# A change to a kernel

A Trainium2 kernel in Tile. Each change is traced through the code before it is run; then its result is given, and at the end why.

## The inputs

From the reference program:

~~~python
D_MODEL = 1024
BATCH = 1
SEQ = 1024
DEPTH = 1
GDN_HEADS = 4
GDN_HEAD_DIM = 128
GDN_WIDTH = GDN_HEADS * GDN_HEAD_DIM
CONV_WIDTH = 4
CHUNK = 64
SWA_HEADS = 8
SWA_HEAD_DIM = 64
SWA_WIDTH = SWA_HEADS * SWA_HEAD_DIM
DILATED_PATTERNS = ((128, 1), (512, 4), (2048, 16))
NUM_BUCKETS = 32
MAX_DISTANCE = 2048
MIX_WIDTH = GDN_WIDTH + SWA_WIDTH
IN_SIZES = (GDN_WIDTH, GDN_WIDTH, GDN_WIDTH, GDN_WIDTH, GDN_HEADS, GDN_HEADS,
            SWA_WIDTH, SWA_WIDTH, SWA_WIDTH)
IN_COLS = sum(IN_SIZES)
D_FF = ((-(-8 * D_MODEL // 3)) + 255) // 256 * 256
RMS_EPS = 1e-6
DEPTH_2 = 2
GRID_W = 64
CTX_LEN = 256
HEAD_DIM = 64
RWKV_HEADS = 6
GQA_Q_HEADS = 6
GQA_KV_HEADS = 2
GQA_REP = GQA_Q_HEADS // GQA_KV_HEADS
NA_HEADS = 4
RWKV_W = RWKV_HEADS * HEAD_DIM
GQA_W = GQA_Q_HEADS * HEAD_DIM
GQA_KV_W = GQA_KV_HEADS * HEAD_DIM
NA_W = NA_HEADS * HEAD_DIM
D_MIX = RWKV_W + GQA_W + NA_W
DECAY_RANK = 32
ICLR_RANK = 32
D_IN = sum(_SPLIT_SIZES)
Q_BLOCK = 128
NA_WIN_ROWS = 8
def setup_inputs(seed=0):
    out = dict(first_inputs(seed))
    for name, value in second_inputs(seed + 1).items():
        if name != "x":
            out[name + "_2"] = value
    return out
def setup_inputs(seed=0):
    import zlib
    import numpy as np
    out = dict(_drawn_inputs(seed))
    spreads = {}
    factors = {'ctx_2': 8.0,
     'c_ctx_2': 5.988,
     'b_mod_2': 8.0,
     'decay_w2_2': 8.0,
     'iclr_a0_2': 3.223,
     'iclr_a2_2': 2.901,
     'rwkv_k_k_2': 28.338,
     'rwkv_k_a_2': 8.0,
     'rwkv_gn_g_2': 8.0,
     'rwkv_gn_b_2': 64.0,
     'gqa_q_norm_2': 8.0,
     'gqa_k_norm_2': 8.0,
     'na_rpb_2': 64.0,
     'ln_b_2': 4.155}
    for name, (base, spread) in spreads.items():
        noise = np.random.default_rng([zlib.crc32(name.encode()), seed]).standard_normal(out[name].shape)
        drawn = base * np.exp(spread * noise) if base else spread * noise
        out[name] = __import__('jax').numpy.asarray(drawn.astype(out[name].dtype))
    for name, factor in factors.items():
        out[name] = (out[name] * factor).astype(out[name].dtype)
    return out
~~~

## The kernel

This version passes the check below. Parts that the changes do not touch are left out, as marked.

~~~python
import math
from contextlib import ExitStack
import numpy as np
import concourse.bass as bass
import concourse.tile as tile
import concourse.bacc as bacc
from concourse.bass_utils import run_bass_kernel_spmd
from concourse import mybir
F32 = mybir.dt.float32
F32R = mybir.dt.float32r
BF16 = mybir.dt.bfloat16
AF = mybir.ActivationFunctionType
ALU = mybir.AluOpType
AX = mybir.AxisListType
PSUM = bass.MemoryType.PSUM
DRAM = bass.MemoryType.DRAM
NEG = -1.0e30
FULL = [[(b, 0, 512)] for b in range(8)]
DENSE = {"mm": FULL[0] + FULL[1], "a": FULL[2] + FULL[3], "r": FULL[4] + FULL[5] + FULL[6]}
FINISH = {"mm": FULL[0] + FULL[1] + FULL[5] + FULL[7], "r": FULL[6] + FULL[2] + FULL[3]}
WOUT = {"mm": FULL[0] + FULL[1] + FULL[2] + FULL[3], "r": FULL[4] + FULL[5] + FULL[6]}
ATT = {"a": FULL[2], "t": FULL[3], "pv": FULL[4]}
PROJ = {**ATT, "mm": FULL[0] + FULL[1], "r": FULL[5] + FULL[6] + FULL[7]}
FIRST = {**ATT, "mm": FULL[0], "r": FULL[0], "o": FULL[1], "g": FULL[5], "h": [(6, 0, 256), (6, 256, 512)],
         "s": FULL[7]}
SECOND = {**ATT, "f": FULL[2] + FULL[3] + FULL[4], "mm": FULL[0] + FULL[1], "h": [(5, 0, 256), (6, 0, 256), (5, 256, 512), (6, 0, 256)], "z": [(6, 256, 384), (6, 384, 512)],
          "s": [(7, 0, 128), (7, 128, 256)], "py": [(7, 256, 512)]}
class Consts:
    def __init__(self):
        self.parts, self.pos, self.n = [], {}, 0
    def add(self, name, a):
        a = np.asarray(a, np.float32).reshape(128, -1)
        self.pos[name] = (self.n, a.shape[1])
        self.parts.append(a)
        self.n += a.shape[1]
    def array(self):
        return np.ascontiguousarray(np.concatenate(self.parts, axis=1))
def shape_constants():
# ... lines 39 to 44 left out
    for d in range(2):
        r, q = (j, t) if d == 0 else (t, j)
        M = (r > q) & (r // 32 == q // 32) & (r // 16 != q // 16)
# ... lines 48 to 62 left out
class K:
    def __init__(self, tc, cst_ap, pos, pool, ps, dp):
        self.tc, self.nc, self.pos, self.cpool, self.ps, self.dp = tc, tc.nc, pos, pool, ps, dp
        n = cst_ap.shape[1]
        self.cst = pool.tile([128, n], F32, name="cst")
        self.nc.sync.dma_start(self.cst, cst_ap)
        self.neghalf = pool.tile([128, 1], F32, name="neghalf")
        self.nc.gpsimd.memset(self.neghalf, -0.5)
        self.ones = pool.tile([128, 64], F32, name="ones")
        self.nc.gpsimd.memset(self.ones, 1.0)
        self.zero = pool.tile([128, 1], F32, name="zero")
# ... lines 74 to 76 left out
        self.banks = [ps.tile([128, 512], F32, name=f"bank{i}") for i in range(8)]
    def c(self, name):
        o, n = self.pos[name]
        return self.cst[:, o:o + n]
    @property
    def ident(self):
        return self.c("ident")
    def bank(self, shape, tag):
        places = self.places[tag]
        i = self.turn.get(tag, 0)
        self.turn[tag] = i + 1
        b, c0, c1 = places[i % len(places)]
        n = math.prod(shape[1:])
        assert n <= c1 - c0, (shape, tag)
        v = self.banks[b][:shape[0], c0:c0 + n]
        if len(shape) > 2:
            names = " ".join(f"a{j}" for j in range(1, len(shape)))
            v = v.rearrange(f"p ({names}) -> p {names}", **{f"a{j}": shape[j] for j in range(1, len(shape))})
        return v
    def clear(self, tag):
        for b, c0, c1 in self.places[tag]:
            self.nc.vector.memset(self.banks[b][:, c0:c1], 0.0)
    def copy(self, out, in_, scale=None):
        self.flip ^= 1
        if self.flip:
            if scale is None:
                self.nc.scalar.copy(out, in_)
            else:
                self.nc.scalar.activation(out, in_, AF.Copy, scale=scale)
        elif scale is None:
            self.nc.vector.tensor_copy(out, in_)
        else:
            self.nc.vector.tensor_scalar(out, in_, scale, None, ALU.mult)
    def rsqrt(self, out, in_, scale, eps):
        nc = self.nc
        nc.gpsimd.tensor_scalar(out, in_, float(scale), float(eps), ALU.mult, ALU.add)
        nh = self.neghalf
        for _ in range(len(out.shape) - 2):
            nh = nh.unsqueeze(2)
        nc.gpsimd.tensor_tensor(out, out, nh.to_broadcast(list(out.shape)), ALU.pow)
    def flip64(self, out, in_, so, si):
        nc = self.nc
        if so.start == 0:
            nc.tensor.transpose(out[so], in_[si], self.ident[si, si])
        else:
            nc.tensor.matmul(out[so], lhsT=in_[si], rhs=self.ident[si, si], start=True, stop=True)
    def split(self, hi, lo, raw, eng=None):
        self.nc.scalar.copy(hi, raw)
        (eng or self.nc.gpsimd).tensor_tensor(lo, raw, hi.bitcast(F32), ALU.subtract)
        return hi, lo
    def stack(self, out, raw, lo):
        self.nc.scalar.copy(out, raw)
        self.nc.gpsimd.tensor_tensor(out[lo], raw[lo], out[lo].bitcast(F32), ALU.subtract)
class Halves:
    def __init__(self, kt=8):
        self.kt, self.parts = kt, []
    def add(self, pool, name, t0, n):
        self.parts.append((t0, n, [pool.tile([128, self.kt, n], F32R, name=f"{name}{i}") for i in range(2)]))
    def at(self, kk, t0, n):
        for a, m, pair in self.parts:
            if a <= t0 and t0 + n <= a + m:
                return [t[:, kk, t0 - a:t0 - a + n] for t in pair]
class Dense:
    def __init__(self, k, pools, rpool, width=256, raws=1):
        self.k, self.pools, self.rpool, self.width, self.raws, self.turn = k, pools, rpool, width, raws, 0
    def load(self, segs, kt=8, width=None, pool=None):
# ... lines 143 to 148 left out
        hi = pool.tile([128, kt, width], F32R, tag=f"whi{i}", name="whi", bufs=1)
        lo = pool.tile([128, kt, width], F32R, tag=f"wlo{i}", name="wlo", bufs=1)
        for ap, c0 in segs:
            n = ap.shape[1]
            rw = min(128, width) if kt == 8 else width // 2
            for a in range(0, n, rw):
                m = min(rw, n - a)
                raw = self.rpool.tile([128, kt, rw], F32, tag="wraw", name="wraw", bufs=self.raws)[:, :, :m]
# ... lines 157 to 160 left out
    def product(self, p, lhs, rhs):
        nc = self.k.nc
        n = len(lhs)
        for kk in range(n):
            (lh, ll), (rh, rl) = lhs[kk], rhs[kk]
            nc.tensor.matmul(p, lhsT=lh, rhs=rh, start=kk == 0, stop=False)
            nc.tensor.matmul(p, lhsT=lh, rhs=rl, start=False, stop=False)
            nc.tensor.matmul(p, lhsT=ll, rhs=rh, start=False, stop=kk == n - 1)
    def chan(self, w, c0, hT, toks, evict, tag="mm"):
        kt = hT.kt
        for t0, n in toks:
            p = self.k.bank([128, 512], tag)[:, :n]
            self.product(p, [(w[0][:, i, c0:c0 + 128], w[1][:, i, c0:c0 + 128]) for i in range(kt)],
                         [hT.at(i, t0, n) for i in range(kt)])
            evict(p, t0, n)
    def tok(self, w, c0, n, hT, t0, evict=None, tag="mm", p=None):
        kt = hT.kt
        if p is None:
            p = self.k.bank([128, 512], tag)[:, :n]
        self.product(p, [hT.at(i, t0, 128) for i in range(kt)],
                     [(w[0][:, i, c0:c0 + n], w[1][:, i, c0:c0 + n]) for i in range(kt)])
        if evict is not None:
            evict(p)
def interleave(streams):
    live = [[g, n, 0.0] for g, n in streams]
    while live:
        for s in list(live):
            s[2] += s[1]
            while s[2] >= 1.0:
                s[2] -= 1.0
                try:
                    next(s[0])
                except StopIteration:
                    live.remove(s)
                    break
def row_bc(ap, n):
    return bass.AP(tensor=ap.tensor, offset=ap.offset, ap=[[0, 128], [1, n]])
def custom(ap, off, dims):
    return bass.AP(tensor=ap.tensor, offset=ap.offset + off, ap=[list(ap.ap[0])] + [list(d) for d in dims])
def tri_inverse(k, pool, At, dirs, tag, bufs=2, keep=2, copies=2, eng=None, out=None):
    nc = k.nc
    eng = eng or nc.vector
    def new(nm, shape=(128, 4, 64), bufs=bufs):
        return pool.tile(list(shape), F32, tag=tag + nm, name=tag + nm, bufs=bufs)
    def blocks(f):
        for b in range(4):
            for h in range(2):
                f(slice(h * 64, h * 64 + 64), b)
# ... lines 209 to 214 left out
    C = new("C", (128, 4, 16))
    nc.vector.tensor_reduce(C, s4, AX.X, ALU.add)
    D = k.dp.tile([8, 16, 64], F32, tag=tag + "D", name=tag + "D", bufs=4)
    nc.sync.dma_start(D.rearrange("b j x -> (b j) x"), C.rearrange("p u t -> p (u t)"))
    R = new("R", (128, 16, 4, 16), copies)
    nc.sync.dma_start(R, bass.AP(tensor=D.tensor, offset=D.offset, ap=[[1024, 8], [0, 16], [1, 1024]]))
# ... lines 221 to 241 left out
    U = new("U")
# ... lines 243 to 248 left out
    T = new("T")
# ... lines 250 to 253 left out
    X = new("X")
# ... lines 255 to 259 left out
    def quarters(f):
        for b, (s, o) in enumerate(half):
            for h in (0, 64):
                f(b, slice(h + s, h + s + 32), slice(h + o, h + o + 32), slice(s, s + 32), slice(o, o + 32))
# ... lines 264 to 266 left out
    T = new("T", (128, 4, 32))
    nc.vector.tensor_copy(T, pt)
    U = (out or pool).tile([128, 4, 64], F32, tag=tag + "F", name=tag + "F", bufs=keep)
# ... lines 270 to 273 left out
    X = new("X", (128, 4, 32))
    nc.scalar.activation(X, p, AF.Copy, scale=-1.0)
# ... lines 276 to 289 left out
class Stacked:
    def __init__(self, k, wk, width, bufs, raw):
        self.k, self.wk, self.width, self.bufs, self.raw = k, wk, width, bufs, raw
    def both(self, out, src):
        for i in range(2):
            self.k.nc.sync.dma_start(out[i * 64:i * 64 + 64], src)
    def keys(self, srcs, piece):
        self.kt = []
        for h, src in enumerate(srcs):
            n = src.shape[1]
            t = [self.wk.tile([128, self.width], F32R, tag=f"k{h}{i}", name=f"k{h}{i}", bufs=1)[:, :n] for i in "hl"]
            for a in range(0, n, piece):
                m = min(piece, n - a)
                raw = self.raw(m)
                self.both(raw, src[:, a:a + m])
                self.k.split(t[0][:, a:a + m], t[1][:, a:a + m], raw)
            self.kt.append(t)
    def query(self, srcs):
        raw = self.wk.tile([128, 2, 128], F32, tag="qraw", name="qraw", bufs=self.bufs[0])
        for h, src in enumerate(srcs):
            self.both(raw[:, h], src)
        q = self.wk.tile([128, 2, 128], F32R, tag="qst", name="qst", bufs=self.bufs[1])
        self.k.stack(q, raw, slice(64, 128))
        return q
    def score(self, q, first=0):
        return lambda h, a, n, kt=self.kt: [(q[:, h], t[:, first + a:first + a + n]) for t in kt[h]]
def attend(k, wk, jobs, width, bufs, lag, tag="S"):
# ... lines 317 to 319 left out
    def scores():
        for segs, blocks, out in jobs:
            P = []
            total = sum(n for n, _, _ in segs)
            for h in range(2):
# ... lines 325 to 327 left out
                s = wk.tile([128, width], F32, tag=tag, name="S", bufs=bufs)
                mx = wk.tile([128, 7], F32, tag="mx", name="mx", bufs=6)
# ... lines 330 to 356 left out
    def values(blocks, out, P):
# ... lines 358 to 361 left out
        last = None
        def products(t, grp):
            for i, (h, c0, V) in enumerate(grp):
                seen[h] += 1
                nc.tensor.matmul(pv[h * 64:h * 64 + 64], lhsT=V, rhs=t[:V.shape[0], i],
                                 start=seen[h] == 1, stop=seen[h] == len(blocks))
        for g0 in range(0, len(parts), size):
# ... lines 369 to 373 left out
            t = wk.tile([128, 4, 128], F32, tag="PT", name="PT", bufs=2)
# ... lines 375 to 404 left out
D = 1024
T = 1024
B_SLOTS = 5
def norm_T(k, wk, x_tiles, g, hT, t0, junk=None):
    nc = k.nc
    n = len(x_tiles)
    for x in x_tiles:
        j = junk() if junk else wk.tile([128, D], BF16, tag="junk", name="junk", bufs=1)
        ss = wk.tile([128, 1], F32, tag="ss", name="ss", bufs=4)
        nc.scalar.activation(j, x, AF.Square, accum_out=ss)
        rs = wk.tile([128, 1], F32, tag="rs", name="rs", bufs=4)
# ... lines 416 to 426 left out
TOKS = [(0, 512), (512, 512)]
def proj_swa(k, I, dn, wk, hT, B, pr):
    W = I["w_in"]
    for i, (c0, sc) in enumerate(((2056, 0.125), (2568, None), (3080, None))):
        w = dn.load([(W[:, c0 + pr * 128:c0 + pr * 128 + 128], 0)])
        o = wk.tile([128, T + 4], F32, tag="t", name="sqkv", bufs=B_SLOTS)[:, :T]
# ... lines 433 to 435 left out
    v = wk.tile([128, 8, 128], F32, tag="sv", name="sv", bufs=1)
# ... lines 437 to 442 left out
def proj_delta(k, I, dn, wk, hT, B):
    nc = k.nc
    W = I["w_in"]
    def slot(nm):
        return wk.tile([128, T + 4], F32, tag="t", name=nm, bufs=B_SLOTS)
# ... lines 448 to 457 left out
        raw = slot("raw")
# ... lines 459 to 476 left out
def proj_gate(k, I, dn, wk, hT, B):
    nc = k.nc
    W = I["w_in"]
    for i in range(4):
        w = dn.load([(W[:, 1536 + i * 128:1664 + i * 128], 0)])
        gt = wk.tile([128, T + 4], F32, tag="t", name="gt", bufs=B_SLOTS)[:, :T]
        th = wk.tile([128, T + 4], F32, tag="t", name="gth", bufs=B_SLOTS)[:, :T]
        def ev(p, t0, n):
            nc.scalar.activation(th[:, t0:t0 + n], p, AF.Tanh, scale=0.5)
            nc.vector.scalar_tensor_tensor(gt[:, t0:t0 + n], th[:, t0:t0 + n], 1.0, p, ALU.add, ALU.mult)
        dn.chan(w, 0, hT, TOKS, ev)
        nc.sync.dma_start(B.gate[:, i, :], gt)
def bias_tables(k, I, wk, B):
    nc = k.nc
    lnn = wk.tile([128, T + 4], F32, tag="t", name="lnn", bufs=B_SLOTS)[:, :T]
    nc.sync.dma_start(lnn, I["lnn"])
    for h in range(8):
        t = wk.tile([128, T], F32, tag="toep", name="toep", bufs=2)
        nc.sync.dma_start(t, I["toep"][h])
        nc.gpsimd.tensor_tensor(t, t, lnn, ALU.add)
        nc.sync.dma_start(B.bias[h], t)
def dilated(k, I, dn, wk, we, hT, B):
    nc = k.nc
    st = Stacked(k, we, T, (1, 2), lambda n: wk.tile([128, T + 4], F32, tag="t", name="kraw", bufs=B_SLOTS)[:, :n])
    def jobs():
        for pr in range(4):
# ... lines 503 to 505 left out
            for h in range(2):
                t = wk.tile([128, T], F32, tag="toep", name="toep", bufs=2)
                nc.sync.dma_start(t, B.bias[pr * 2 + h])
                tp.append(t)
            for Q in range(8):
# ... lines 511 to 514 left out
                def out(pv, pr=pr, qs=qs):
                    yo = wk.tile([128, 128], F32, tag="yo", name="yo", bufs=2)
                    k.copy(yo, pv)
                    nc.sync.dma_start(B.ydr[:, 4 + pr, qs], yo)
# ... lines 519 to 521 left out
def delta_scalars(k, I, wk, B):
    nc = k.nc
    S = B.S = {}
    sh = [128, 8, 4]
    def t32(nm):
        S[nm] = wk.tile(sh, F32, name="ds_" + nm, bufs=1)
        return S[nm]
# ... lines 529 to 535 left out
    al = wk.tile([128, 2, 4], F32, name="al", bufs=1)
    nc.sync.dma_start(al[:, 0], row_bc(I["a_log"], 4))
    nc.sync.dma_start(al[:, 1], row_bc(I["dt_bias"], 4))
    z, e, ea = t32("z"), t32("e"), wk.tile([128, 4], F32, name="ea", bufs=1)
# ... lines 540 to 559 left out
def delta_rule(k, I, wk, we, B):
    nc = k.nc
    S = B.S
    H4 = [128, 4, 128]
    state = wk.tile(H4, F32, tag="state", name="state", bufs=2)
    nc.gpsimd.memset(state, 0.0)
    def bc(ap, n):
        return ap.unsqueeze(2).to_broadcast([128, 4, n])
    def prep(b):
        P = type("P", (), {})()
        bs = slice(b * 128, b * 128 + 128)
        def t4(nm, shape=(128, 4, 128), bufs=2):
            t = (we if nm in ("src", "kb", "E", "A", "kbe") else wk).tile(list(shape), F32, tag=nm, name=nm, bufs=bufs)
            setattr(P, nm, t)
            return t
# ... lines 575 to 597 left out
        E = t4("E", (128, 4, 2, 64), 1)
# ... lines 599 to 609 left out
        A, AE = t4("A", (128, 4, 64), 1), t4("AE", (128, 4, 64))
# ... lines 611 to 622 left out
        P.U = yield from tri_inverse(k, we, A, [(0, 4, 0)], "g", bufs=1, copies=1, eng=nc.gpsimd, out=wk)
# ... lines 624 to 631 left out
    def scan(P, b, state):
        po = k.bank(H4, "o")
        for c in range(2):
# ... lines 635 to 639 left out
            vn = wk.tile(H4, F32, tag="vn", name="vn", bufs=1)
# ... lines 641 to 644 left out
            sg = wk.tile(H4, F32, tag="sg", name="sg", bufs=1)
# ... lines 646 to 650 left out
            state = wk.tile(H4, F32, tag="state", name="state", bufs=2)
            nc.vector.tensor_tensor(state, pst, sg, ALU.add)
            yield
        ss = wk.tile([128, 4], F32, tag="oss", name="oss", bufs=2)
        j = wk.tile(H4, F32, tag="oj", name="oj", bufs=1)
        for h in range(4):
            nc.scalar.activation(j[:, h], po[:, h], AF.Square, accum_out=ss[:, h:h + 1])
        f = wk.tile([128, 4], F32, tag="of", name="of", bufs=2)
# ... lines 659 to 672 left out
    P = yield from prep(0)
    for b in range(8):
# ... lines 675 to 688 left out
        P = P2
def mixers(k, tc, I, B):
    nc = k.nc
    with tc.tile_pool(name="b1", bufs=1, reuse_waits="tile", side="left") as wk, \
            tc.tile_pool(name="b1e", bufs=1, reuse_waits="tile", side="right") as we:
        B.convw = wk.tile([128, 12, 4], F32, name="convw")
        nc.sync.dma_start(B.convw, I["convw"])
        B.onorm = wk.tile([128, 1], F32, name="onorm")
        nc.sync.dma_start(B.onorm, I["onorm"])
        gpre = wk.tile([128, 8], F32, name="gpre")
        nc.sync.dma_start(gpre, I["g_mix_pre"])
        B.ab = wk.tile([128, 8, 8], F32, name="ab")
        B.ss = wk.tile([128, 2, 8, 4], F32, name="ssq")
# ... lines 702 to 704 left out
        def slot():
            return wk.tile([128, T + 4], F32, tag="t", name="x", bufs=B_SLOTS)[:, :T]
# ... lines 707 to 724 left out
def w_out1(k, tc, I, B, hT, gffn):
    nc = k.nc
    pool = lambda name, side: tc.tile_pool(name=name, bufs=1, reuse_waits="tile", side=side)
    with pool("w1r", "right") as wr, pool("w1a", "right") as wa, pool("w1b", "right") as wb, pool("b1o", "left") as wk:
        dn = Dense(k, [wa, wb, wb, wb], wr, raws=5)
        ws = [dn.load([(I["w_out"][:, c * 256:c * 256 + 256], 0)]) for c in range(4)]
        gpost = wk.tile([128, D], F32, name="gpost")
        nc.sync.dma_start(gpost, row_bc(I["g_mix_post"], D))
        xs = []
        for t in range(8):
            x = wk.tile([128, D], F32, tag="x", name="x", bufs=3)
# ... lines 736 to 738 left out
            for i in (1, 0):
                yr = wk.tile([128, 4, 128], F32, tag="yr", name="yr", bufs=2)
                nc.sync.dma_start(yr, B.ydr[:, i * 4:i * 4 + 4, ts_])
                if i == 0:
                    gt = wk.tile([128, 4, 128], F32, tag="gt", name="gt", bufs=2)
                    nc.sync.dma_start(gt, B.gate[:, :, ts_])
                    nc.vector.tensor_tensor(yr, yr, gt, ALU.mult)
                yh = wk.tile([128, 4, 128], F32R, tag=f"yh{i}", name="yh", bufs=2)
                yl = wk.tile([128, 4, 128], F32R, tag=f"yl{i}", name="yl", bufs=2)
# ... lines 748 to 760 left out
def post_norm(k, wk, halves, g, x, inplace=False):
    nc = k.nc
    ss = wk.tile([128, 2], F32, tag="pss", name="pss", bufs=3)
    rs = wk.tile([128, 1], F32, tag="prs", name="prs", bufs=3)
    for i, p in enumerate(halves):
        junk = wk.tile([128, 512], BF16, tag="pj", name="pj", bufs=1)
# ... lines 767 to 769 left out
    for i, p in enumerate(halves):
        c = slice(i * 512, i * 512 + 512)
        o = p if inplace else wk.tile([128, 512], F32, tag="ptmp", name="ptmp", bufs=2)
        nc.vector.scalar_tensor_tensor(o, p, rs, g[:, c], ALU.mult, ALU.mult)
        (nc.vector if inplace else nc.gpsimd).tensor_tensor(o if inplace else x[:, c], x[:, c], o, ALU.add)
def ffn(k, I, hT, dn, fp, wm, wk, side):
    nc = k.nc
    groups = [(max(a - 2, 0), a + 1) for a in range(0, 22, 3)]
    f = fp.tile([128, 8, D], F32, name="f")
    def up(m):
        w = dn.load([(I["w_gate"][:, m * 128:m * 128 + 128], 0), (I["w_up"][:, m * 128:m * 128 + 128], 128)])
        gh = wk.tile([128, T], F32R, tag="gh", name="gh", bufs=4)
        gl = wk.tile([128, T], F32R, tag="gl", name="gl", bufs=4)
        for t0, n in TOKS:
# ... lines 784 to 787 left out
            th = wm.tile([128, 512], F32, tag="fth", name="fth", bufs=2)
# ... lines 789 to 800 left out
        def down(w, c, t):
            ts_ = slice(t * 128, t * 128 + 128)
            p = k.bank([128, 512], "a")
            dn.product(p, [(g[0][:, ts_], g[1][:, ts_]) for g in gts], [(w[0][:, i], w[1][:, i]) for i in range(n)])
            o = f[:, t, c * 512:c * 512 + 512]
            if a == 0:
                nc.scalar.copy(o, p)
            else:
                nc.vector.tensor_tensor(o, p, o, ALU.add)
# ... lines 810 to 824 left out
def block1(k, tc, I, dp, M):
    nc = k.nc
    B = type("B", (), {})()
    B.spill = dp.tile([128, 12, T], F32, name="spill1")
    B.gate = dp.tile([128, 4, T], F32, name="gate1")
    B.bias = dp.tile([8, 128, T], F32, name="bias1")
    B.sqk = dp.tile([128, 4, 2, T], F32, name="sqk1")
    B.ydr = dp.tile([128, 8, T], F32, name="ydr1")
    B.x1 = dp.tile([T, D], F32, name="x1")
    mixers(k, tc, I, B)
    pool = lambda name, side: tc.tile_pool(name=name, bufs=1, reuse_waits="tile", side=side)
    weights, rest = ExitStack(), ExitStack()
    with pool("b1f", "left") as hp:
        gffn = hp.tile([128, 8], F32, name="gffn")
# ... lines 839 to 847 left out
        gpost = fp.tile([128, D], F32, name="gpost2")
# ... lines 849 to 852 left out
    def tile_(t):
        x = xp.tile([128, D], F32, tag="x2", name="x2", bufs=2)
        nc.sync.dma_start(x, B.x1[t * 128:t * 128 + 128])
        post_norm(k, xp, [f[:, t, :512], f[:, t, 512:]], gpost, x, True)
        return f[:, t]
    return dn, weights, rest, tile_
D = 1024
NT = 1280
CTX = 256
SEG = [(0, 256), (256, 512), (768, 512)]
LAT = SEG[1:]
DECAY = 0.5 * math.exp(-0.5)
ALPHA = 4 ** 0.25
def mods(k, wk, I, M):
    nc = k.nc
    cc = wk.tile([128, 2, D], F32, name="cc")
    nc.sync.dma_start(cc, bass.AP(tensor=I["cc"].tensor, offset=I["cc"].offset, ap=[[0, 128], [1, 2 * D]]))
    for v in range(2):
        for i in range(2):
            c = cc[:, v, i * 512:i * 512 + 512]
            th = wk.tile([128, 512], F32, tag="fth", name="mth", bufs=2)
# ... lines 874 to 877 left out
    for l in range(2):
        bm = wk.tile([128, 24], F32, tag="bm", name="bm", bufs=2)
        nc.sync.dma_start(bm, I["b_mod"][l])
        t = wk.tile([128, 2, 24, 2], F32, tag="mt", name="mt", bufs=2)
        for c in range(24):
            for i in range(2):
                w = wk.tile([128, 512], F32, tag="wm", name="wm", bufs=4)
                nc.sync.dma_start(w, I["w_mod"][l][c * 128:c * 128 + 128, i * 512:i * 512 + 512])
                for v in range(2):
                    j = wk.tile([128, 512], BF16, tag="mj", name="mj", bufs=1)
# ... lines 888 to 890 left out
        s = wk.tile([128, 2, 24], F32, tag="ms", name="ms", bufs=2)
        nc.vector.tensor_tensor(s, t[:, :, :, 0], t[:, :, :, 1], ALU.add)
        nc.vector.tensor_tensor(s, s, bm[:, None, :].to_broadcast([128, 2, 24]), ALU.add)
        for v in range(2):
# ... lines 895 to 898 left out
            g = wk.tile([8, 128], F32, tag="grow", name="grow", bufs=2)
# ... lines 900 to 902 left out
def heads_rsqrt_bc(k, wk, sq, t0, n, scale, mode, eps, tag="r", slow=False):
# ... lines 904 to 908 left out
    rs = wk.tile([128, 10, 2], F32, tag="hrs", name="hrs", bufs=2)[:, :nb]
# ... lines 910 to 927 left out
def project(k, I, l, last, hp, dn, hT, L):
    nc = k.nc
    W = I["w_in2"][l]
    seg_q = LAT if last else SEG
    def slot(nm):
        return hp.tile([128, 1284], F32, tag="t5", name=nm, bufs=4)
    w = None
    for j in range(10):
        if j % 2 == 0:
            w = dn.load([(W[:, j * 128:j * 128 + 256], 0)])
        raw = slot("raw")
        nc.gpsimd.memset(raw[:, 0:1], 0.0)
        nc.gpsimd.memset(raw[:, 257:259], 0.0)
        nc.gpsimd.memset(raw[:, 1283:1284], 0.0)
        kind = (j - 1) % 3 if j else -1
        segs = LAT if (last and kind == 0) else SEG
        if segs is LAT:
            nc.gpsimd.memset(raw[:, 1:257], 0.0)
        def ev(p, t0, n):
            o = t0 + (1 if t0 < CTX else 3)
            k.copy(raw[:, o:o + n], p)
        dn.chan(w, j % 2 * 128, hT, segs, ev)
        a = slot("cv")
        cw = L.conv[:, j]
        nc.vector.tensor_scalar(a[:, 0:1282], raw[:, 1:1283], cw[:, 1:2], None, ALU.mult)
# ... lines 953 to 955 left out
        if j == 0:
            nc.scalar.activation(a[0:64, 0:1282], a[0:64, 0:1282], AF.Tanh)
            nc.sync.dma_start(L.R[:, 12, 0:256], c)
            nc.sync.dma_start(L.R[:, 12, 256:], t)
        else:
            pr = (j - 1) // 3
            idx = pr * 4 + (0, 1, 3)[kind]
            nc.sync.dma_start(L.R[:, idx, 0:256], c)
            nc.sync.dma_start(L.R[:, idx, 256:], t)
            if kind == 2:
                for b0, m in ((0, 4), (4, 4), (8, 2)):
# ... lines 967 to 970 left out
                    vt = hp.tile([128, 2, 4, 64], F32, tag="vt", name="vt", bufs=2)
                    k.copy(vt[:, :, :m], p[:, :m].rearrange("p b (h v) -> p h b v", h=2))
                    for c in range(2):
                        for h in range(2):
                            nc.sync.dma_start(L.vT[:, pr, h, b0 * 2 + c:(b0 + m) * 2:2], vt[c * 64:c * 64 + 64, h, :m])
            if kind == 1:
                sq = slot("sq")
                nc.scalar.activation(sq[:, 0:256], c, AF.Square, scale=L.kk[:, pr:pr + 1])
                nc.scalar.activation(sq[:, 256:1280], t, AF.Square, scale=L.kk[:, pr:pr + 1])
                kn = raw
                for b0, m, p in heads_rsqrt_bc(k, hp, sq, 0, NT, 1.0, "max", 1e-12):
                    for b in ((b0, 2), (b0 + 2, 2)) if b0 == 0 else ((b0, m),):
                        o = b[0] * 128 + (0 if b[0] < 2 else 2)
# ... lines 984 to 995 left out
    for t in range(10):
        p = k.bank([128, 512], "mm")[:, :384]
        dn.tok(wv, 0, 384, hT, t * 128, p=p)
        nv = hp.tile([128, 384], F32, tag="nv", name="nv", bufs=2)
        k.copy(nv, p)
        nc.sync.dma_start(L.nv[:, t], nv)
def project_rest(k, I, l, last, hp, dn, hT, L):
    nc = k.nc
    W = I["w_in2"][l]
    seg_q = LAT if last else SEG
    def slot(nm):
        return hp.tile([128, 512], F32, tag=nm, name=nm, bufs=1)
# ... lines 1008 to 1011 left out
            def ev(p, t0, n):
                if j < 4:
                    k.copy(o, p, scale=0.125 if j < 2 else None)
                else:
                    th = slot("fth")[:, :n]
                    nc.scalar.activation(th, p, AF.Tanh, scale=0.5)
                    nc.vector.scalar_tensor_tensor(o, th, 1.0, p, ALU.add, ALU.mult)
# ... lines 1019 to 1021 left out
def qk_norm(k, wk, p, t, last, L):
    nc = k.nc
    H = [128, 8, 64]
    p3 = p.rearrange("p (h d) -> p h d", d=64)
    xg = wk.tile(H, F32, tag="xg", name="xg", bufs=2)
    y = wk.tile(H, F32, tag="yr", name="yr", bufs=2)
    z = wk.tile(H, F32, tag="zr", name="zr", bufs=1)
    ss = wk.tile([128, 8], F32, tag="qss", name="qss", bufs=2)
# ... lines 1030 to 1045 left out
    for j in range(4):
        if j < 3:
            src = wk.tile([128, 2, 64], F32, tag="qsrc", name="qsrc", bufs=3)
# ... lines 1049 to 1053 left out
    o = wk.tile([128, 4, 128], F32, tag="qkT", name="qkT", bufs=2)
# ... lines 1055 to 1057 left out
def pick(t3, f, b):
    if b > f:
        return t3[:, f:b + 1:b - f]
    e = b - 1
    return t3[:, f:(e if e >= 0 else None):b - f]
def rwkv(k, wk, we, l, last, L):
# ... lines 1064 to 1066 left out
    AHEAD = 3
    NS = AHEAD + 1
    SK = [[wk.tile([128, 2, 4, 64], F32, name=f"SK{a}{h}", bufs=1) for h in range(2)] for a in range(NS)]
    HS = [slice(0, 64), slice(64, 128)]
# ... lines 1071 to 1076 left out
    def t1(nm, shape, bufs=1):
        pool = we if nm in ("X", "th", "c", "ec", "enc", "kd", "bd", "be", "kap", "A") else wk
        return pool.tile(list(shape), F32, tag=nm, name=nm, bufs=bufs)
    U4 = [128, 4, 64]
    y, bt = {}, {}
    def want(s):
        return not (last and s < 2)
    def first(s):
        return s in (0, 2, 3, 4, 5)
    def group(s):
        return min(fwd[s], bwd[s])
    def prep(i):
        pr, s = i // 10, i % 10
        pc = slice(pr, pr + 1)
        f, b = fwd[s], bwd[s]
        P = type("P", (), {})()
        P.i, P.s, P.pr, P.sk = i, s, pr, SK[i % NS]
# ... lines 1094 to 1096 left out
        X = P.X = t1("X", (128, 4, 2, 128), 2)
        for d, blk in ((0, f), (1, b)):
            c = slice(blk * 128, blk * 128 + 128)
            nc.sync.dma_start(X[:, 0:3, d], L.R[:, pr * 4:pr * 4 + 3, c])
            nc.sync.dma_start(X[:, 3, d], L.R[:, 12, c])
# ... lines 1102 to 1105 left out
        for kind in range(2):
            for d in range(2):
                nc.tensor.matmul(pz[:, kind, d], lhsT=L.w2[:, kind * 2 + d, pr * 128:pr * 128 + 128],
                                 rhs=X[:, 3, d], start=True, stop=True)
        th = t1("th", (128, 2, 2, 128))
        for kind in range(2):
            for d in range(2):
                nc.scalar.activation(th[:, kind, d], pz[:, kind, d], AF.Tanh, scale=0.5,
                                     bias=L.w0[:, kind * 2 + d, pc])
        lw = th[:, 0]
        nc.vector.tensor_scalar(lw, th[:, 0], 1.0, None, ALU.add)
        c_ = t1("c", (128, 2, 128))
        nc.vector.tensor_tensor_scan(out=c_[:, 0], data0=k.c("reset"), data1=lw[:, 0], initial=0.0,
                                     op0=ALU.mult, op1=ALU.add)
        nc.vector.tensor_tensor_scan(out=c_[:, 1][:, ::-1], data0=k.c("reset"), data1=lw[:, 1][:, ::-1],
                                     initial=0.0, op0=ALU.mult, op1=ALU.add)
        ec = t1("ec", (128, 260))
        nc.gpsimd.memset(custom(ec, 0, [(194, 2), (65, 2), (1, 1)]), 1.0)
        for d in range(2):
            nc.scalar.activation(custom(ec, 1 - d + d * 130, [(65, 2), (1, 64)]),
                                 c_[:, d].rearrange("p (c t) -> p c t", t=64), AF.Exp, scale=-DECAY)
        P.wc = t1("wc", (128, 2, 2), NS)
        nc.vector.tensor_copy(P.wc, custom(ec, 64, [(66, 2), (65, 2)]))
        enc = t1("enc", (128, 2, 128))
        nc.scalar.activation(enc, c_, AF.Exp, scale=DECAY)
        yield
        kd, bd = t1("kd", (128, 2, 128)), t1("bd", (128, 2, 128))
        nc.scalar.activation(kd, th[:, 1], AF.Identity, scale=L.ka[:, 0, pc], bias=L.ka[:, 1, pc])
        nc.gpsimd.tensor_tensor(kd, kd, kx, ALU.mult)
        nc.vector.scalar_tensor_tensor(bd, th[:, 1], 1.0, kk, ALU.add, ALU.mult)
        be, ka = t1("be", (128, 4, 64)), t1("kap", (128, 4, 64))
        flat = lambda t: t.rearrange("p u t -> p (u t)").rearrange("p (d x) -> p d x", d=2)
        nc.vector.scalar_tensor_tensor(flat(be), bd, 0.5, enc, ALU.mult, ALU.mult)
# ... lines 1139 to 1148 left out
        G = P.G = [t1(f"G{h}", (128, 4, 128), NS) for h in range(2)]
# ... lines 1150 to 1160 left out
        A, P.AB = t1("A", U4, 2), t1("AB", U4, NS)
# ... lines 1162 to 1184 left out
        P.bt = t1("betok", U4, NS)
        nc.scalar.copy(P.bt, pb)
        yield
        P.U = yield from tri_inverse(k, we, A, [(0, 2, 0), (2, 4, 1)], "w", bufs=AHEAD, keep=NS, copies=1,
                                     eng=nc.gpsimd, out=wk)
        return P
    def scan(P):
        s = P.s
        nxt = SK[(P.i + 1) % NS]
        py = k.bank([128, 2, 2, 64], "py") if want(s) else None
        for ci in range(2):
# ... lines 1196 to 1201 left out
            W = t1("W", (128, 2, 64), 2)
# ... lines 1203 to 1208 left out
            SA = t1("SA", (128, 2, 64), 2)
# ... lines 1210 to 1241 left out
    def blocks(ap, g):
        return pick(ap.rearrange("p (b t) -> p b t", t=128), g, 1 if g == 0 else 11 - g)
# ... lines 1244 to 1298 left out
def attention(k, I, wk, l, last, L):
    nc = k.nc
    st = Stacked(k, wk, NT, (3, 3), lambda n: wk.tile([128, 640], F32, tag="kraw", name="kraw", bufs=1)[:, :n])
    def put(j, ts_):
        def out(pv):
            yo = wk.tile([128, 128], F32, tag="yo", name="yo", bufs=2)
            k.copy(yo, pv)
            nc.sync.dma_start(L.ydr[:, j, ts_], yo)
        return out
    def tiles():
        for t in ([] if last else [0, 1]) + [2, 3, 8, 9, 4, 5, 6, 7]:
            yield t, slice(t * 128, t * 128 + 128)
    def jobs():
        st.keys([L.gqk[h * 64:h * 64 + 64, 3] for h in range(2)], 640)
        v = wk.tile([128, 10, 128], F32, tag="nav", name="nav", bufs=2)
        nc.sync.dma_start(v, L.nv[:, :, 0:128])
        for j in range(3):
            for t, ts_ in tiles():
                nk = NT if t >= 2 else CTX
                q = st.query([L.gqk[h * 64:h * 64 + 64, j, ts_] for h in range(2)])
                yield ([(nk, st.score(q), None)],
                       [(b * 128, lambda h, b=b, v=v: v[:, b, h * 64:h * 64 + 64]) for b in range(nk // 128)],
                       put(3 + j, ts_))
        for p in range(2):
            v = wk.tile([128, 10, 128], F32, tag="nav", name="nav", bufs=2)
            st.keys([L.nqk[h * 64:h * 64 + 64, 2 + p] for h in range(2)], 640)
            nc.sync.dma_start(v, L.nv[:, :, 128 + p * 128:256 + p * 128])
            def val(b, rows=128):
                return lambda h, v=v: v[:rows, b, h * 64:h * 64 + 64]
            for t, ts_ in tiles():
                q = st.query([L.nqk[h * 64:h * 64 + 64, p, ts_] for h in range(2)])
                if t < 2:
                    segs, blocks = [(CTX, st.score(q), None)], [(b * 128, val(b)) for b in range(2)]
                else:
                    r0 = (t - 2) * 2
                    if r0 in (0, 2, 12, 14):
                        R0, nr = (0 if r0 < 8 else 8), 8
                        b0 = (R0 - r0 + 7) * 64
                    else:
                        R0, nr, b0 = r0 - 4, 9, 16 * 64
                    n = nr * 64
                    if t < 5 or t > 7:
                        bias = []
                        for h in range(2):
                            b = wk.tile([128, 576], F32, tag="nab", name="nab", bufs=4)
                            nc.sync.dma_start(b[:, :n], I["rpb"][l, p * 2 + h][:, b0:b0 + n])
                            bias.append(b)
                    segs = [(n, st.score(q, CTX + R0 * 64), lambda h, bias=bias: bias[h]),
                            (CTX, st.score(q), None)]
                    blocks = [(n + b * 128, val(b)) for b in range(2)]
                    blocks += [(i * 128, val(2 + R0 // 2 + i)) for i in range(4)]
                    if nr == 9:
                        blocks.append((512, val(6 + R0 // 2, 64)))
                yield segs, blocks, put(6 + p, ts_)
    yield from attend(k, wk, jobs(), NT, 5, 3)
def finish(k, tc, I, l, last, L, M, src, dst, done):
    nc = k.nc
    pool = lambda name, side: tc.tile_pool(name=f"{name}{l}", bufs=1, reuse_waits="tile", side=side)
    with pool("fr", "right") as wr, pool("fa", "right") as wa, pool("fb", "right") as wb, pool("fy", "right") as wy, \
# ... lines 1358 to 1361 left out
        gate = wy.tile([128, 2, D], F32, name="gaterows")
        for v in range(2):
            nc.sync.dma_start(gate[:, v], M.gate[l][v:v + 1].to_broadcast([128, D]))
        for t in range(2 if last else 0, 10):
            ts_ = slice(t * 128, t * 128 + 128)
            y = []
            for o, e in ((3, 8), (0, 3)):
                n = e - o
                yr = wy.tile([128, n, 128], F32, tag=f"yr{o}", name="yr", bufs=2)
                gt = wy.tile([128, n, 128], F32, tag=f"gt{o}", name="gt", bufs=1)
# ... lines 1372 to 1374 left out
                yh = wy.tile([128, n, 128], F32R, tag=f"yh{o}", name="yh", bufs=2)
                yl = wy.tile([128, n, 128], F32R, tag=f"yl{o}", name="yl", bufs=2)
                k.split(yh, yl, yr)
                y.append((o, n, yh, yl))
            x = wk.tile([128, D], F32, tag="lx", name="lx", bufs=4)
            nc.sync.dma_start(x, src(t))
            if rows is None:
                rows = wk.tile([128, 2, D], F32, name="lnrows")
                nc.sync.dma_start(rows[:, 0], row_bc(I["ln_g"][l], D))
                nc.sync.dma_start(rows[:, 1], row_bc(I["ln_b"][l], D))
            st = wk.tile([128, 2, 6], F32, tag="lst", name="lst", bufs=2)
            for hf in range(2):
# ... lines 1387 to 1392 left out
                tmp = wk.tile([128, 512], F32, tag="ltmp", name="ltmp", bufs=2)
# ... lines 1394 to 1396 left out
            mv = wk.tile([128, 4], F32, tag="lmv", name="lmv", bufs=2)
            nc.vector.bn_aggr(mv[:, 0:2], st)
            k.rsqrt(mv[:, 2:3], mv[:, 1:2], 1.0, 1e-5)
            nc.vector.scalar_tensor_tensor(mv[:, 3:4], mv[:, 0:1], -1.0, mv[:, 2:3], ALU.mult, ALU.mult)
# ... lines 1401 to 1405 left out
def h_tile(k, wk, M, l, xs, t, hT):
    nc = k.nc
    v = 1 if t < 2 else 0
    for kk in range(8):
        p = k.bank([128, 2, 128], "r")
        for i in range(2):
            nc.tensor.transpose(p[:, i], xs[i][:, kk * 128:kk * 128 + 128], k.ident)
        full = wk.tile([128, 256], F32, tag="hfull", name="hfull", bufs=3)
        nc.vector.tensor_scalar(full, p.rearrange("p a b -> p (a b)"), M.sc[l][:, kk, v:v + 1],
                                M.sh[l][:, kk, v:v + 1], ALU.mult, ALU.add)
        k.split(*hT.at(kk, t * 128, 256), full)
def params(k, I, l, lp, L):
    nc = k.nc
    def par(nm, shape):
        t = lp.tile(list(shape), F32, name=nm)
        nc.sync.dma_start(t, I[nm][l])
        return t
    L.conv = par("conv2", (128, 10, 3))
    L.w2 = par("w2z", (128, 4, 384))
    L.w0 = par("w0", (128, 4, 3))
    nc.vector.tensor_scalar(L.w0, L.w0, 0.5, None, ALU.mult)
    L.kk = par("kk2", (128, 3))
    ka = par("ka2", (128, 3))
    L.ka = lp.tile([128, 2, 3], F32, name="kah")
    nc.vector.tensor_scalar(L.ka[:, 0], ka, 0.5, None, ALU.mult)
    nc.vector.tensor_scalar(L.ka[:, 1], ka, -0.5, 1.0, ALU.mult, ALU.add)
    L.rk, L.gng, L.gnb = par("rk2", (128, 3)), par("gng", (128, 3)), par("gnb", (128, 3))
def front(k, tc, I, l, last, dn, hT, L, dp):
    nc = k.nc
    for nm, shape in (("R", [128, 13, NT]), ("vT", [64, 3, 2, 20, 64]), ("nqk", [128, 4, NT]), ("gqk", [128, 4, NT]),
                      ("nv", [128, 10, 384]), ("gates", [128, 8, NT]), ("ydr", [128, 8, NT])):
        setattr(L, nm, dp.tile(shape, F32, tag=nm + "d", name=f"{nm}{l}", bufs=1))
    with tc.tile_pool(name=f"P{l}", bufs=1, reuse_waits="tile", side="left") as wk:
        L.rope = wk.tile([128, 2, 8, 64], F32, name="rope")
        nc.sync.dma_start(L.rope, I["rope"])
        qkg = wk.tile([128, 2, 64], F32, name="qkg")
        nc.sync.dma_start(qkg, bass.AP(tensor=I["qkg"].tensor, offset=I["qkg"][l].offset, ap=[[0, 128], [64, 2], [1, 64]]))
        L.qkg = wk.tile([128, 8, 64], F32, name="qkg8")
        for h in range(8):
            nc.gpsimd.tensor_copy(L.qkg[:, h], qkg[:, h // 6])
        project(k, I, l, last, wk, dn, hT, L)
def block2(k, tc, I, dp, M, out, dn, weights, rest, tile_):
    nc = k.nc
    xd = [dp.tile([NT, D], F32, name=f"x{l}d") for l in range(2)]
    rows = lambda ap, t: ap[t * 128:t * 128 + 128]
    pool = lambda name, side: tc.tile_pool(name=name, bufs=1, reuse_waits="tile", side=side)
    lps, hps = ExitStack(), ExitStack()
    hT, L = Halves(), type("L", (), {})()
# ... lines 1454 to 1457 left out
    with rest:
        for t in range(0, 10, 2):
            xs = []
            for i in (t, t + 1):
                if i < 2:
                    x = rest.pool.tile([128, D], F32, tag="x2", name="x2", bufs=2)
# ... lines 1464 to 1469 left out
    for l in range(2):
        last = l == 1
        front(k, tc, I, l, last, dn, hT, L, dp)
        weights.close()
        k.places = SECOND
        with pool(f"G{l}", "right") as gp, pool(f"E{l}", "right") as ep, pool(f"W{l}", "right") as rp:
            def rest_and_attention():
                with pool(f"O{l}", "left") as op:
                    for _ in project_rest(k, I, l, last, op, Dense(k, [gp], gp, width=128), hT, L):
                        for _ in range(3):
                            yield
                hps.close()
                with pool(f"A{l}", "left") as ap:
                    yield from attention(k, I, ap, l, last, L)
            interleave([(rwkv(k, rp, ep, l, last, L), 1), (rest_and_attention(), 2.5)])
        lps.close()
        k.places = FINISH
        if last:
            finish(k, tc, I, l, last, L, M, lambda t: rows(xd[1], t), lambda t: rows(out, t - 2), lambda *a: None)
            break
        y, L, hT, pend = L, type("L", (), {})(), Halves(), []
# ... lines 1491 to 1494 left out
        def done(wk, t, x):
            pend.append(x)
            if t < 6 and t % 2:
                h_tile(k, wk, M, 1, pend[-2:], t - 1, hT)
        finish(k, tc, I, l, last, y, M, lambda t: rows(I["ctx"] if t < 2 else xd[0], t), lambda t: rows(xd[1], t), done)
        weights, rest = ExitStack(), ExitStack()
        wa, wb = (weights.enter_context(pool(n, "right")) for n in ("wc", "wd"))
        dn = Dense(k, [wa, wb], wa)
        hT.add(hps.enter_context(pool("H2", "left")), "hB2", *SEG[2])
        with pool("hx", "right") as xp:
            for t in (6, 8):
                xs = [xp.tile([128, D], F32, tag="x2", name="x2", bufs=4) for _ in range(2)]
# ... lines 1507 to 1510 left out
CST = shape_constants()
def t5_bucket(dist):
    d = np.maximum(dist, 1).astype(np.float32)
    lb = 16 + (np.log(d / np.float32(16)) / np.float32(math.log(2048 / 16)) * np.float32(16)).astype(np.int32)
    return np.where(dist < 16, dist, np.minimum(lb, 31))
def layout(inp):
    A = {}
# ... lines 1518 to 1524 left out
        A[n] = f(n)[0].reshape(8, 128).T
    for n in ("g_mix_post", "g_ffn_post", "w_out", "w_gate", "w_up", "w_down"):
        A[n] = f(n)[0]
# ... lines 1528 to 1532 left out
    b = t5_bucket(np.clip(d, 0, 1023))
    A["toep"] = np.where(cnt > 0, np.transpose(f("rel_bias")[b], (2, 0, 1)), np.float32(NEG))
    A["lnn"] = np.log(np.maximum(cnt, 1)).astype(np.float32)
    layout2(f, A)
    A["cst"] = CST.array()
    return {n: np.ascontiguousarray(a) for n, a in A.items()}
def layout2(f, A):
    A["cc"] = np.stack([f("c_2")[0], f("c_ctx_2")], 0)
    A["ctx"] = f("ctx_2")[0]
    A["w_mod"] = f("w_mod_2").transpose(0, 2, 1)
# ... lines 1543 to 1554 left out
    w2 = np.zeros((2, 128, 4, 384), np.float32)
    w0 = np.zeros((2, 128, 4, 3), np.float32)
    for i, (wn, bn) in enumerate((("decay_w2_2", "decay_w0_2"), ("iclr_a2_2", "iclr_a0_2"))):
        for d in range(2):
            r = i * 64 + d * 32
            w2[:, r:r + 32, i * 2 + d] = f(wn)[:, d]
            w0[:, :, i * 2 + d] = f(bn)[:, d].reshape(2, 3, 128).transpose(0, 2, 1)
    A["w2z"], A["w0"] = w2, w0
    for n, m in (("kk2", "rwkv_k_k_2"), ("ka2", "rwkv_k_a_2"), ("rk2", "rwkv_r_k_2"), ("gng", "rwkv_gn_g_2"), ("gnb", "rwkv_gn_b_2")):
        A[n] = f(m).reshape(2, 3, 128).transpose(0, 2, 1)
    A["qkg"] = np.stack([f("gqa_q_norm_2"), f("gqa_k_norm_2")], 1)
    t = np.arange(1024)
    inv = np.float32(10000.0) ** (-np.arange(16, dtype=np.float32) / np.float32(16))
    ar = (t // 64).astype(np.float32)[:, None] * inv
    ac = (t % 64).astype(np.float32)[:, None] * inv
    ang = np.concatenate([ar, ar, ac, ac], -1)
    sgn = np.repeat(np.array([-1, 1, -1, 1], np.float32), 16)
    A["rope"] = np.stack([np.cos(ang), np.sin(ang) * sgn], 0).astype(np.float32).reshape(2, 8, 128, 64).transpose(2, 0, 1, 3)
    A["ln_g"], A["ln_b"] = f("ln_g_2"), f("ln_b_2")
    a, c = np.arange(128)[:, None, None] // 64, np.arange(128)[:, None, None] % 64
# ... lines 1575 to 1589 left out
def whole(tc, I, out):
    with tc.tile_pool(name="k", bufs=1, reuse_waits="tile") as kp, tc.tile_pool(name="ps", bufs=1, space=PSUM) as ps, \
            tc.tile_pool(name="dr", bufs=1, space=DRAM) as dp:
        k = K(tc, I["cst"], CST.pos, kp, ps, dp)
        M = type("M", (), {})()
        M.sc = [kp.tile([128, 8, 2], F32, name=f"sc{l}") for l in range(2)]
        M.sh = [kp.tile([128, 8, 2], F32, name=f"sh{l}") for l in range(2)]
        M.gate = [dp.tile([2, D], F32, name=f"gr{l}") for l in range(2)]
        dn, weights, rest, tile_ = block1(k, tc, I, dp, M)
        block2(k, tc, I, dp, M, out, dn, weights, rest, tile_)
def kernel(**inputs):
    nc = bacc.Bacc("TRN2", target_bir_lowering=False, num_devices=1)
    arrays, I = {}, {}
    for name, a in layout(inputs).items():
        arrays["in_" + name] = a
        I[name] = nc.dram_tensor("in_" + name, a.shape, mybir.dt.from_np(a.dtype), kind="ExternalInput").ap()
    out = nc.dram_tensor("out_x", (T, D), F32, kind="ExternalOutput").ap()
    with tile.TileContext(nc, schedule_with_timeline_sim=True) as tc:
        whole(tc, I, out)
    r = run_bass_kernel_spmd(nc, [arrays], core_ids=[0])
    return r.results[0]["out_x"].reshape(1, T, D)
~~~

## The check

Each version is built for the chip and then run in the instruction-level simulator with its race detector on. The run must end, and the outputs must be finite and agree with the reference within bounds. A version can fail by a data race, a semaphore race, a deadlock, NaN or inf, wrong values, a read of memory that it has not written, or a refusal by the build. The simulator fills memory that was never written with NaN and refuses most reads of bytes that still belong to an earlier tile. Tile gives a tile its slot at its first write; tiles of one tag take their slots in the order in which the code first writes them, while other ready work may be reordered; a deadlock over slots is found when the kernel is built. The race detector takes semaphore waits and drains, with what follows from them, as order. Queue order serves between TensorE's matmuls and transposes, except in the row-tile case below; on another engine it does not order a compute instruction's write after an earlier compute instruction's read, whatever the distance. It also counts as data races, when nothing orders them, two engines on one PSUM bank and 32-partition quadrant, reads included; two matmuls from different row tiles of one tiling mode into one bank and quadrant; and two Pool instructions in which different Q7 cores both read or both write the same 16 partitions, the cores being counted from each operand's start partition. A wait on an engine's compute instruction covers its earlier compute instructions. Most reads of SBUF or PSUM bytes last written under another tensor's name are refused, padding included.

## Change 1, to the kernel above

~~~diff
--- before.py
+++ after.py
@@ -955,8 +955,20 @@
         c, t = a[:, 0:256], a[:, 258:1282]
         if j == 0:
             nc.scalar.activation(a[0:64, 0:1282], a[0:64, 0:1282], AF.Tanh)
-            nc.sync.dma_start(L.R[:, 12, 0:256], c)
-            nc.sync.dma_start(L.R[:, 12, 256:], t)
+            lora = L.R[:, 12]
+            nc.sync.dma_start(lora[:, 0:256], c)
+            nc.sync.dma_start(lora[:, 256:], t)
+            for i in range(4):
+                raw, st = slot("raw")[:96, :NT], slot("cv")[:96, :NT].bitcast(F32R)
+                for q in range(3):
+                    nc.sync.dma_start(raw[q * 32:q * 32 + 32], lora[i * 32:i * 32 + 32])
+                k.stack(st, raw, slice(32, 64))
+                nc.sync.dma_start(L.lora[:, i // 2, i % 2], st)
+            for i in range(0, 4, 2):
+                raw = slot("raw")[:96, :768].rearrange("p (i n) -> p i n", i=2)
+                for q in range(3):
+                    nc.sync.dma_start(raw[q * 32:q * 32 + 32], I["w2"][l, :, i:i + 2])
+                k.stack(L.w2[:, i:i + 2], raw, slice(64, 96))
         else:
             pr = (j - 1) // 3
             idx = pr * 4 + (0, 1, 3)[kind]
@@ -1094,11 +1106,12 @@
         if s == 0:
             for h in range(2):
                 nc.gpsimd.memset(custom(P.sk[h][HS[h]], 0, [(192, 2), (1, 64)]), 0.0)
-        X = P.X = t1("X", (128, 4, 2, 128), 2)
+        X = P.X = t1("X", (128, 3, 2, 128), 2)
+        Z = we.tile([96, 2, 2, 128], F32R, tag="Z", name="Z", bufs=2)
         for d, blk in ((0, f), (1, b)):
             c = slice(blk * 128, blk * 128 + 128)
             nc.sync.dma_start(X[:, 0:3, d], L.R[:, pr * 4:pr * 4 + 3, c])
-            nc.sync.dma_start(X[:, 3, d], L.R[:, 12, c])
+            nc.sync.dma_start(Z[:, :, d], L.lora[:, :, d, c])
             for h in range(2):
                 nc.sync.dma_start(P.sk[h][HS[1 - h], 0, d * 2:d * 2 + 2], L.vT[:, pr, h, blk * 2:blk * 2 + 2])
         r, kx, kk = X[:, 0], X[:, 1], X[:, 2]
@@ -1106,7 +1119,7 @@
         for kind in range(2):
             for d in range(2):
                 nc.tensor.matmul(pz[:, kind, d], lhsT=L.w2[:, kind * 2 + d, pr * 128:pr * 128 + 128],
-                                 rhs=X[:, 3, d], start=True, stop=True)
+                                 rhs=Z[:, kind, d], start=True, stop=True)
         th = t1("th", (128, 2, 2, 128))
         for kind in range(2):
             for d in range(2):
@@ -1421,7 +1434,7 @@
         nc.sync.dma_start(t, I[nm][l])
         return t
     L.conv = par("conv2", (128, 10, 3))
-    L.w2 = par("w2z", (128, 4, 384))
+    L.w2 = lp.tile([96, 4, 384], F32R, name="w2")
     L.w0 = par("w0", (128, 4, 3))
     nc.vector.tensor_scalar(L.w0, L.w0, 0.5, None, ALU.mult)
     L.kk = par("kk2", (128, 3))
@@ -1435,6 +1448,7 @@
     for nm, shape in (("R", [128, 13, NT]), ("vT", [64, 3, 2, 20, 64]), ("nqk", [128, 4, NT]), ("gqk", [128, 4, NT]),
                       ("nv", [128, 10, 384]), ("gates", [128, 8, NT]), ("ydr", [128, 8, NT])):
         setattr(L, nm, dp.tile(shape, F32, tag=nm + "d", name=f"{nm}{l}", bufs=1))
+    L.lora = dp.tile([96, 2, 2, NT], F32R, tag="lorad", name=f"lora{l}", bufs=1)
     with tc.tile_pool(name=f"P{l}", bufs=1, reuse_waits="tile", side="left") as wk:
         L.rope = wk.tile([128, 2, 8, 64], F32, name="rope")
         nc.sync.dma_start(L.rope, I["rope"])
@@ -1481,7 +1495,7 @@
                 hps.close()
                 with pool(f"A{l}", "left") as ap:
                     yield from attention(k, I, ap, l, last, L)
-            interleave([(rwkv(k, rp, ep, l, last, L), 1), (rest_and_attention(), 2.5)])
+            interleave([(rwkv(k, rp, ep, l, last, L), 1), (rest_and_attention(), 2)])
         lps.close()
         k.places = FINISH
         if last:
@@ -1552,14 +1566,13 @@
     A["w_in2"] = f("w_in_2")[:, :, cols]
     A["w_out2"] = f("w_out_2")[:, np.concatenate([np.arange(384), 384 + perm, np.arange(768, 1024)])]
     A["conv2"] = f("rwkv_conv_2")[:, :, cols[:1280]].reshape(2, 3, 10, 128).transpose(0, 3, 2, 1)
-    w2 = np.zeros((2, 128, 4, 384), np.float32)
+    w2 = np.zeros((2, 32, 4, 384), np.float32)
     w0 = np.zeros((2, 128, 4, 3), np.float32)
     for i, (wn, bn) in enumerate((("decay_w2_2", "decay_w0_2"), ("iclr_a2_2", "iclr_a0_2"))):
         for d in range(2):
-            r = i * 64 + d * 32
-            w2[:, r:r + 32, i * 2 + d] = f(wn)[:, d]
+            w2[:, :, i * 2 + d] = f(wn)[:, d]
             w0[:, :, i * 2 + d] = f(bn)[:, d].reshape(2, 3, 128).transpose(0, 2, 1)
-    A["w2z"], A["w0"] = w2, w0
+    A["w2"], A["w0"] = w2, w0
     for n, m in (("kk2", "rwkv_k_k_2"), ("ka2", "rwkv_k_a_2"), ("rk2", "rwkv_r_k_2"), ("gng", "rwkv_gn_g_2"), ("gnb", "rwkv_gn_b_2")):
         A[n] = f(m).reshape(2, 3, 128).transpose(0, 2, 1)
     A["qkg"] = np.stack([f("gqa_q_norm_2"), f("gqa_k_norm_2")], 1)
~~~

### Trace

1. The hunks in order.
   - `project`, j == 0: `lora = L.R[:, 12]` takes the same two DMA writes. Four passes then load 32 rows three times into `raw`, stack them into `st` (a `t5` slot bitcast to F32R), and DMA `st` to `L.lora`. Two more passes load `I["w2"]` and stack it into `L.w2`.
   - `prep`: `X` goes from 4 planes to 3. A new `Z` [96, 2, 2, 128] F32R in `we`, 2 bufs, is filled by sync DMA from `L.lora`.
   - `prep` matmul: `rhs=Z[:, kind, d]`.
   - `params`: `L.w2` becomes an F32R tile [96, 4, 384] with no load.
   - `front`: new DRAM tile `L.lora` [96, 2, 2, NT], F32R.
   - `block2`: interleave rate 2.5 becomes 2.
   - `layout2`: `w2` becomes [2, 32, 4, 384], key `w2`.

2. Does the stacked product give the same sum? `stack` writes the rounded copy to all 96 rows, then `raw - out` to the `lo` rows. For `st`, `slice(32, 64)` gives rows (hi, lo, hi). For `L.w2`, `slice(64, 96)` gives (hi, hi, lo). Contracting over 96 rows gives hi·hi + lo·hi + hi·lo, dropping only lo·lo. The old form had 128 rows, with zeros outside one group of 32. The algebra holds.

3. Do the indices match? For i = 0, rows 0:32 go to `L.lora[:, 0, 0]`. For i = 1, rows 32:64 go to `[:, 0, 1]`. For i = 3, rows 96:128 go to `[:, 1, 1]`. The old row base was `i * 64 + d * 32`, with kind first, which agrees. `w2[:, :, i * 2 + d]` matches `lhsT=L.w2[:, kind * 2 + d, ...]`. The Tanh covers rows 0:64, the two decay groups, before the copies to `lora`. The orientation is right.

4. Are the shapes legal? `raw[q * 32:q * 32 + 32]` at q = 0, 1, 2 covers 0:32, 32:64 and 64:96, each [32, 1280], against a source of [32, 1280]. For the weights, `I["w2"][l, :, i:i + 2]` is [32, 2, 384], and the destination is 768 columns viewed as 2 × 384. `Z[:, :, d]` is [96, 2, 128], and so is `L.lora[:, :, d, c]`. The Pool subtracts are on SBUF only, with all operands starting on the same partition (32 or 64). These fit.

5. Can the four `t5` slots lock? First writes run raw(j=0), cv(j=0), raw(i=0), st(i=0), then raw(i=1), which needs the slot of raw(j=0). That tile's printed readers are the convolution instructions, earlier than the new code, though lines 953 to 955 are left out. st(i=1) needs the slot of cv(j=0), whose readers end with the DMAs to `lora`. Each later pair waits for finished copies, subtracts and stores. The last weight passes need only `raw`. No reader waits on a later tile of the tag, so the ring moves.

6. Who writes `lora` and `L.w2` before they are read? Rows 0:128 of `L.R[:, 12]`, columns 0:256 and 256:1280, come from the two DMAs, then the loads read them through DRAM. The Trainium skill's DMA page says one queue does not order a dependent DMA, so a completion wait is needed; the DRAM tile `L.R` is tracked, so Tile supplies it. `L.w2` planes 0:2 and 2:4 are both written in full in `project`, before `rwkv`. `L.lora` has all four (kind, d) planes written. Nothing is read unwritten.

7. Does space grow past a limit? `X` falls from 4 × 256 × 4 = 4096 to 3072 bytes, two buffers saving 2048. `Z` is 2 × 2 × 128 × 4 = 2048 bytes, two buffers adding 4096. The net is +2048 bytes per partition in `E`. `L.w2` keeps 6144 bytes. The pool total cannot be formed, since parts of `prep` are left out.

8. Are the new DMA operands legal for their issuer? `nc.sync.dma_start(L.lora[:, i // 2, i % 2], st)` has an F32R destination and F32R source. `nc.sync.dma_start(Z[:, :, d], L.lora[:, :, d, c])` again has both F32R. Equal dtypes suggest a plain copy. The Trainium skill's page "DMA: Bandwidth & Descriptors" says otherwise: a float32r source is read as float32, so a float32r destination always casts, and a cast during DMA is reserved to SWDGE, issued from GpSimd. It adds that this is enforced at build time. Both new DMAs are on `nc.sync`, which is HWDGE.

9. Could some bitcast make these DMAs plain float32? `st` is explicitly `.bitcast(F32R)`, `L.lora` is `dp.tile([96, 2, 2, NT], F32R, ...)`, and `Z` is `we.tile([96, 2, 2, 128], F32R, ...)`. None is viewed back as F32 at the DMA. The printed older code loads F32 raw tiles by DMA and forms F32R by `nc.scalar.copy` in `split` or `stack`; `both(raw, src)` is such a case. The first offending instruction is the store of `st` at j = 0, i = 0, emitted in `front` for l = 0, before any `rwkv` code.

10. The remaining places. The matmul has both operands F32R, K = 96 from partition 0, output [128, 128] in one bank region, `start=True`; nothing in it conflicts. Whether lines left out of `rwkv` still read plane 3 of `X` is not visible. The rate change only alters emission order of the two streams, and the left-out `attend` and `scan` lines settle no fault there.

11. Forecast. The arithmetic, indices, slots and first writes close. The fault met first, and on every schedule, is the dtype of the two sync DMAs into F32R, which the build should refuse as casts on a hardware queue. The remaining doubt is whether the builder treats F32R to F32R as no cast; the unformed space total is a smaller doubt and points to the same kind of failure.

Verdict before the run: the build refuses it (chance of passing: 15 in 100).

### Result

The version was refused by the build.

~~~text
ValueError: only gpsimd can initiate dmas that cast (dtypes that differ, or float32r to float32r), but attempted to cast in_=AP(tensor=Tile(name='cv_12651', shape=VecI64([128, 1284]), dtype=dt.float32r, base_partition=0, manual_sbuf_range=None, manual_base_name=None, donated_from=None), offset=0, ap=[[1284, 96], [1, 1280]], const_val=None, runtime_checks=(), dep_tracking_offset=None) to out=AP(tensor=Tile(name='lora0_12537', shape=VecI64([96, 2, 2, 1280]), dtype=dt.float32r, base_partition=0, manual_sbuf_range=None, manual_base_name=None, donated_from=None), offset=0, ap=[[5120, 96], [1, 1280]], const_val=None, runtime_checks=(), dep_tracking_offset=None)
  line 1612, in whole: block2(k, tc, I, dp, M, out, dn, weights, rest, tile_)
  line 1486, in block2: front(k, tc, I, l, last, dn, hT, L, dp)
  line 1460, in front: project(k, I, l, last, wk, dn, hT, L)
  line 966, in project: nc.sync.dma_start(L.lora[:, i // 2, i % 2], st)
~~~

## Trying a fix

Step 8 found this fault: the message refuses the store of `cv_12651` ([96, 1280], float32r) into `lora0_12537` at line 966. The load of `Z` has the same float32r pair on `nc.sync`. Both need the queue that may cast, GpSimd's, which keeps the operands float32r.

~~~diff
--- before.py
+++ after.py
@@ -964,5 +964,5 @@
                     nc.sync.dma_start(raw[q * 32:q * 32 + 32], lora[i * 32:i * 32 + 32])
                 k.stack(st, raw, slice(32, 64))
-                nc.sync.dma_start(L.lora[:, i // 2, i % 2], st)
+                nc.gpsimd.dma_start(L.lora[:, i // 2, i % 2], st)
             for i in range(0, 4, 2):
                 raw = slot("raw")[:96, :768].rearrange("p (i n) -> p i n", i=2)
@@ -1112,5 +1112,5 @@
             c = slice(blk * 128, blk * 128 + 128)
             nc.sync.dma_start(X[:, 0:3, d], L.R[:, pr * 4:pr * 4 + 3, c])
-            nc.sync.dma_start(Z[:, :, d], L.lora[:, :, d, c])
+            nc.gpsimd.dma_start(Z[:, :, d], L.lora[:, :, d, c])
             for h in range(2):
                 nc.sync.dma_start(P.sk[h][HS[1 - h], 0, d * 2:d * 2 + 2], L.vT[:, pr, h, blk * 2:blk * 2 + 2])
~~~

GpSimd is the issuer that the message allows for float32r to float32r, and the values were already rounded by `stack`, so a second rounding should leave them alone. Tile still tracks `st`, `L.lora` and `Z`. The refusal hid everything after `project`: the net 2048 bytes per partition that `Z` adds in `E`, and left-out lines that may still read plane 3 of `X`. Those weigh more than the changed queue. Chance of passing: 66 in 100.

The patched version was refused by the build.

~~~text
ValueError: Not enough space for pool "O0" with 4 kb per partition, max_allocated=0 in MemoryType.SB. There was 3.21875 kb per partition left
  Pool allocated at kernel.py:1491
  line 1621, in kernel: whole(tc, I, out)
  line 1604, in whole: with tc.tile_pool(name="k", bufs=1, reuse_waits="tile") as kp, tc.tile_pool(name="ps", bufs=1, space=PSUM) as ps, \
~~~

### A second try, on top of the first

The first fault is gone: no DMA is refused now, and a shortage of space that it hid shows. Pool `O0` wants 4 kb per partition, two `slot` tags of 512 float32 each if so; 3.21875 kb are left, 0.78125 too few. The change set this off in pool `E`, open while `O0` is: the two buffers of `X` fell from 8192 to 6144 bytes, but `Z`, 2 × 2 × 128 × 4 = 2048 bytes, came with `bufs=2` and adds 4096. The net 2048 bytes are 2 kb, without which 5.21875 kb would be left. `L.w2` still takes 6144 bytes. A repair has to give back at least 0.78125 kb; one buffer of `Z` gives back all 2 kb, so pool `A` also gets its old space. `Z` is read only by the four matmuls of its own `prep`.

~~~diff
--- before.py
+++ after.py
@@ -1108,5 +1108,5 @@
                 nc.gpsimd.memset(custom(P.sk[h][HS[h]], 0, [(192, 2), (1, 64)]), 0.0)
         X = P.X = t1("X", (128, 3, 2, 128), 2)
-        Z = we.tile([96, 2, 2, 128], F32R, tag="Z", name="Z", bufs=2)
+        Z = we.tile([96, 2, 2, 128], F32R, tag="Z", name="Z", bufs=1)
         for d, blk in ((0, f), (1, b)):
             c = slice(blk * 128, blk * 128 + 128)
~~~

`E` returns to its old total, 6144 + 2048 = 8192 bytes for `X` and `Z`, so `O0` has 5.21875 kb for its 4 and later pools have what they had. With one slot, each load of `Z` waits for the previous `prep`'s matmuls, which need nothing later, so no ring of waits closes. What remains is the run itself: the GpSimd loads waiting in the Pool queue, and the 96-row F32R products against the bounds. Chance of passing: 80 in 100.

The patched version passed the check.

The run confirms both halves together: both DMAs pass on GpSimd, and `O0` fits with `Z` in one buffer. It was not run on a chip. This cures the fault for the check and keeps the float32r stacking. It gives up overlap between loading one `Z` and the matmuls that read the one before. That `O0` holds two `slot` tags was a guess at left-out lines; the repair does not need it.

## Why change 1 failed

Two rules of the build decide the case. By the Trainium skill's page on DMA, a float32r destination always casts, and a cast needs SWDGE, which GpSimd issues. Before the change, the printed loads on `nc.sync` went into F32 tiles, and `split` or `stack` formed the float32r values on engines. The second rule is space: pools open together share a partition's bytes, so a pool that grows can leave too little for one opened later, and the refusal names the later pool.

On a chip. The build refuses this version, so no program exists and nothing reaches a chip.

The trace in hindsight. Step 8 decided the first refusal, by joining the F32R dtypes of both sides to the rule that such a DMA always casts; step 9 closed the escape through a bitcast and named the store that the message prints. The doubt in step 11, whether the builder takes F32R to F32R as no cast, is settled: it takes it as a cast. Step 7's space doubt came true: its net of +2048 bytes recounts correctly, and the shortage showed in `O0`, not in `E`. The trace could not form that total from the printed lines. The patched version's pass bears out the algebra, indices and slots of steps 2 to 5, of which step 5 rested partly on left-out convolution lines; step 10 rested partly on left-out lines of `rwkv`, `attend` and `scan`.

To carry over. When a change stores or loads float32r data by DMA, check the dtype of both sides at each call and the issuing engine: float32r to float32r counts as a cast, though the dtypes are equal, and the build refuses a cast on any queue but GpSimd's. Then count each added buffer against the space that all pools open at the same time share, not only against its own pool.
